# A change to a kernel

A Trainium2 kernel in raw Bass. Each change is traced through the code before it is run; then its result is given, and at the end why.

## The inputs

From the reference program:

~~~python
D_MODEL = 1024
BATCH = 1
SEQ = 1024
DEPTH = 2
N_MIXERS = 2
N_LAYERS_A = (DEPTH + 1) // 2
N_LAYERS_B = DEPTH // 2
CHUNK = 64
EPS = 1e-6
GDN_HEADS = 8
GDN_DK = 128
GDN_DV = 128
GDN_CONV = 4
GDN_QK = GDN_HEADS * GDN_DK
GDN_V = GDN_HEADS * GDN_DV
GDN_QKV = 2 * GDN_QK + GDN_V
GDN_IN = 2 * GDN_QK + 2 * GDN_V + 2 * GDN_HEADS
GLA_HEADS = 4
GLA_DK = D_MODEL // 2 // GLA_HEADS
GLA_DV = D_MODEL // GLA_HEADS
GLA_GATE_RANK = 16
GLA_TAU = 16.0
GLA_K = GLA_HEADS * GLA_DK
GLA_V = GLA_HEADS * GLA_DV
GLA_IN = 2 * GLA_K + 2 * GLA_V + GLA_GATE_RANK
D_FF = 2816
FFN_CONV = 3
kernel_name = "hybrid_gdn_gla_convglu_sandwich"
_drawn_inputs = setup_inputs
def setup_inputs(seed: int = 0) -> dict:
    key = jax.random.key(seed)
    ks = jax.random.split(key, 20)
    f32 = jnp.float32
    nrm = lambda k, shape, scale: jax.random.normal(k, shape, f32) * scale
    gain = lambda k, shape: 1.0 + 0.05 * jax.random.normal(k, shape, f32)
    dt = jnp.exp(jax.random.uniform(ks[4], (N_LAYERS_A, GDN_HEADS), f32,
                                    np.log(1e-3), np.log(1e-1)))
    return {
        "x": jax.random.normal(ks[0], (BATCH, SEQ, D_MODEL), f32),
        "gdn_w_in": nrm(ks[1], (N_LAYERS_A, D_MODEL, GDN_IN), D_MODEL ** -0.5),
        "gdn_conv_w": nrm(ks[2], (N_LAYERS_A, GDN_CONV, GDN_QKV), GDN_CONV ** -0.5),
        "gdn_a_log": jnp.log(jax.random.uniform(ks[3], (N_LAYERS_A, GDN_HEADS), f32, 1.0, 16.0)),
        "gdn_dt_bias": dt + jnp.log(-jnp.expm1(-dt)),
        "gdn_o_norm": gain(ks[5], (N_LAYERS_A, GDN_DV)),
        "gdn_w_out": nrm(ks[6], (N_LAYERS_A, GDN_V, D_MODEL), GDN_V ** -0.5),
        "gla_w_in": nrm(ks[7], (N_LAYERS_B, D_MODEL, GLA_IN), D_MODEL ** -0.5),
        "gla_w_gate_up": nrm(ks[8], (N_LAYERS_B, GLA_GATE_RANK, GLA_K), GLA_GATE_RANK ** -0.5),
        "gla_gate_bias": nrm(ks[9], (N_LAYERS_B, GLA_K), 0.1),
        "gla_o_norm": gain(ks[10], (N_LAYERS_B, GLA_DV)),
        "gla_w_out": nrm(ks[11], (N_LAYERS_B, GLA_V, D_MODEL), GLA_V ** -0.5),
        "mix_pre_norm": gain(ks[12], (DEPTH, D_MODEL)),
        "mix_post_norm": gain(ks[13], (DEPTH, D_MODEL)),
        "ffn_pre_norm": gain(ks[14], (DEPTH, D_MODEL)),
        "ffn_post_norm": gain(ks[15], (DEPTH, D_MODEL)),
        "ffn_w_up": nrm(ks[16], (DEPTH, D_MODEL, 2 * D_FF), D_MODEL ** -0.5),
        "ffn_conv_w": nrm(ks[17], (DEPTH, FFN_CONV, 2 * D_FF), FFN_CONV ** -0.5),
        "ffn_w_down": nrm(ks[18], (DEPTH, D_FF, D_MODEL), D_FF ** -0.5),
    }
def setup_inputs(seed=0):
    import zlib
    import numpy as np
    out = dict(_drawn_inputs(seed))
    spreads = {}
    factors = {}
    for name, (base, spread) in spreads.items():
        noise = np.random.default_rng([zlib.crc32(name.encode()), seed]).standard_normal(out[name].shape)
        drawn = base * np.exp(spread * noise) if base else spread * noise
        out[name] = __import__('jax').numpy.asarray(drawn.astype(out[name].dtype))
    for name, factor in factors.items():
        out[name] = (out[name] * factor).astype(out[name].dtype)
    return out
~~~

## The kernel

This version passes the check below. Parts that the changes do not touch are left out, as marked.

~~~python
from contextlib import ExitStack
import concourse.bass as bass
from concourse import mybir
P = 128
T = 1024
D = 1024
KT = D // P
NT = T // P
HALF = 512
EPS = 1e-6
F32 = mybir.dt.float32
F32R = mybir.dt.float32r
ACT = mybir.ActivationFunctionType
ALU = mybir.AluOpType
AX_X = mybir.AxisListType.X
# ... lines 16 to 30 left out
    def sem(name):
        made.append(ctx.enter_context(nc.semaphore(tag + name)))
        return made[-1]
# ... lines 34 to 44 left out
def ffn(nc, ctx, layer, w_up, conv_w, w_down, x_hi, x_lo, acc):
    sb, ps = buffers(nc, ctx)
    n_ = f"f{layer}_"
    sem = semaphores(nc, ctx, n_)
# ... lines 49 to 64 left out
    s_silu = sem("gate_activated")
# ... lines 66 to 81 left out
    def sync(sp):
# ... lines 83 to 91 left out
        def body(g):
# ... lines 93 to 102 left out
    def gpsimd(pool):
        def split(g, c):
            pool.wait_ge(s_hi, 6 * g + c + 1)
            k = slot(c)
            pool.tensor_tensor(w_lo[k][:, :], raw[k][:, :], w_hi[k][:, :].bitcast(F32), ALU.subtract) \
                .then_inc(s_lo, 1)
        def body(g):
# ... lines 110 to 112 left out
    def scalar(act):
        def high(g, c):
            act.wait_ge(s_raw[slot(c)], 16 * turn(g, c) + 16)
            if isinstance(g, int):
                if c >= RING:
                    act.wait_ge(s_up, c - RING + 1)
            elif c in (3, 4):
                act.wait_ge(s_bank, 2 * NT * g)
            else:
                act.wait_ge(s_up, 4 * g + (0, 1, 2, None, None, 3)[c])
            act.activation(w_hi[slot(c)][:, :], raw[slot(c)][:, :], ACT.Copy).then_inc(s_hi, 1)
        def silu(g, j):
            act.wait_ge(s_conv, 4 * g + 2 * j + 1)
            act.activation(gate[:, :], gate[:, :], ACT.Silu).then_inc(s_silu, 1)
# ... lines 127 to 133 left out
        def body(g):
# ... lines 135 to 152 left out
    def add_down(dve, g, start, stop):
        for b in range(start, stop):
            dve.wait_ge(s_bank, 2 * NT * g + b + 1)
            part = acc[:, b // 2, (b % 2) * HALF:(b % 2 + 1) * HALF]
            dve.tensor_tensor(part, down_ps[b % 4][:, :], part, ALU.add).then_inc(s_free, 1)
    def add_tile(dve, c, s):
        for half in range(2):
            dve.wait_ge(s_bank, 2 * NT * (GROUPS - 1) + 2 * c + half + 1)
            part = acc[:, bass.ds(c, 1), half * HALF:(half + 1) * HALF].rearrange("p a d -> p (a d)")
            dve.tensor_tensor(part, down_ps[2 * s + half][:, :], part, ALU.add).then_inc(s_free, 1)
    def vector(dve):
        def conv(g, k, out, down=None):
# ... lines 165 to 176 left out
            dve.scalar_tensor_tensor(out=out[:, 2:T], in0=src[:, 0:T - 2], scalar=w[:, 0, 0:1],
                                     in1=out[:, 2:T], op0=ALU.mult, op1=ALU.add).then_inc(s_conv, 1)
        def hidden(g, j, down=None):
# ... lines 180 to 183 left out
            dve.wait_ge(s_silu, 2 * g + j + 1)
# ... lines 185 to 194 left out
        def body(g):
# ... lines 196 to 219 left out
    def tensor(pe):
# ... lines 221 to 235 left out
        def body(g):
# ... lines 237 to 249 left out
def token_pass(nc, tag, consts, x_in, x_out, post_gain, pre_gain, x_hi, x_lo, acc=None, lead=None,
               mixed=None, w_out=None):
    ident, eps = consts["ident"], consts["eps"]
    ctx = ExitStack()
    with ctx:
        sb, ps = buffers(nc, ctx)
        n_ = tag + "_"
        sem = semaphores(nc, ctx, n_)
# ... lines 258 to 362 left out
        def _(act):
# ... lines 364 to 368 left out
            def m_deviation(i, s):
# ... lines 370 to 377 left out
                act.activation(std[s][:, 0:1], ss[s][:, 0:1], ACT.Sqrt, scale=1.0 / D,
                               bias=eps[:, 0:1]).then_inc(s_mstd, 1)
            def x_deviation(i, s):
# ... lines 381 to 386 left out
                act.activation(std[1 - s][:, 1:2], ss[1 - s][:, 1:2], ACT.Sqrt, scale=1.0 / D,
                               bias=eps[:, 0:1]).then_inc(s_xstd, 1)
# ... lines 389 to 413 left out
        def split_weight(engine, kt):
            engine.wait_ge(s_whi, kt + 1)
            engine.tensor_tensor(w_lo[:, kt, :], w_raw[kt % 4][:, :], w_hi[:, kt, :].bitcast(F32),
                                 ALU.subtract).then_inc(s_wlo[kt % 2], 1)
        def mixed_low(engine, i, s):
            engine.wait_ge(s_ohi, i * 2 + s + 1)
            engine.tensor_tensor(o_lo[s][:, :, :], o_raw[s][:, :, :], o_hi[s][:, :, :].bitcast(F32),
                                 ALU.subtract).then_inc(s_olo, 1)
        @block.gpsimd
        def _(pool):
            def step(i, s, lags):
# ... lines 425 to 428 left out
                if post_gain is not None and 0 in lags:
                    pool.wait_ge(s_post, i * 2 + s + 1)
                    pool.wait_ge(s_xin[s], 16 * i + 16)
                    pool.tensor_tensor(xn[s][:, :], xn[s][:, :], xt[s][:, :], ALU.add).then_inc(s_xn, 1)
# ... lines 433 to 439 left out
        def _(dve):
            def step(i, s, lags):
# ... lines 442 to 460 left out
                if 2 in lags:
                    at = bass.ds((i * 2 + s - 2) * P, P)
                    dve.wait_ge(s_xhi, i * 2 + s - 1)
                    dve.tensor_tensor(x_lo[:, :, at], turned[s][:, :, :], x_hi[:, :, at].bitcast(F32),
                                      ALU.subtract).then_inc(s_free, 1)
# ... lines 466 to 477 left out
        def _(pe):
# ... lines 479 to 488 left out
            def product(s, half, kt):
# ... lines 490 to 515 left out
def constants(nc, ctx):
# ... lines 517 to 520 left out
    eps = sb("eps", [P, 1])
# ... lines 522 to 548 left out
def first_pass(nc, consts, x_in, pre_gain, x_hi, x_lo):
    ident, eps = consts["ident"], consts["eps"]
    ctx = ExitStack()
    with ctx:
        sb, ps = buffers(nc, ctx)
        sem = semaphores(nc, ctx, "first_")
# ... lines 555 to 579 left out
        def _(act):
            def deviation(c):
# ... lines 582 to 586 left out
                act.activation(std[:, c:c + 1], ss[:, c:c + 1], ACT.Sqrt, scale=1.0 / D,
                               bias=eps[:, 0:1]).then_inc(s_std, 1)
            def high(c):
                act.wait_ge(s_turn, c + 1)
                act.activation(x_hi[:, :, c * P:(c + 1) * P], turned[c % RINGS][:, :, :], ACT.Copy).then_inc(s_hi, 1)
# ... lines 592 to 598 left out
        def _(dve):
# ... lines 600 to 609 left out
            def low(c):
                at = slice(c * P, (c + 1) * P)
                dve.wait_ge(s_hi, c + 1)
                dve.tensor_tensor(x_lo[:, :, at], turned[c % RINGS][:, :, :], x_hi[:, :, at].bitcast(F32),
                                  ALU.subtract).then_inc(s_lo, 1)
# ... lines 615 to 632 left out
GATE_KINDS = 6
G_LOG, G_BETA, G_CUM, G_CUM_EXP, G_TO_END, G_CHUNK = range(GATE_KINDS)
B = 16
# ... lines 636 to 645 left out
def wide(column, n=P):
    return column.unsqueeze(2).to_broadcast([P, column.shape[1], n])
def each(mask, n=NT):
    return mask.unsqueeze(1).to_broadcast([mask.shape[0], n, mask.shape[1]])
def gdn(nc, consts, w_in, w_gates, conv_w, a_log, dt_bias, o_gain, x_hi, x_lo, mixed, cum_rows):
    ident, upper, ones, eps = consts["ident"], consts["upper"], consts["ones"], consts["eps"]
    ctx = ExitStack()
    with ctx:
        sb, ps = buffers(nc, ctx)
        sem = semaphores(nc, ctx, "g_")
# ... lines 656 to 662 left out
        qT, kT, vT = (sb(f"g_{x}T", [P, T]) for x in "qkv")
# ... lines 664 to 669 left out
        decay = chunks("decay")
        from_start = chunks("fromstart")
# ... lines 672 to 679 left out
        columns = sb("g_columns", [P, T])
        cumT = sb("g_cumT", [H * NT, P])
        wTn = chunks("wTn")
        qdT = chunks("qdT")
# ... lines 684 to 688 left out
        hg = sb("g_hg", [P, GATE_KINDS, NT])
# ... lines 690 to 698 left out
        ssk, stdk, rsk, ssq, stdq, rq = (sb(f"g_{x}", [P, NT]) for x in ("ssk", "stdk", "rsk", "ssq", "stdq", "rq"))
# ... lines 700 to 713 left out
        pm = ps("g_pm", [P, T])
# ... lines 715 to 721 left out
        def by_chunk(x, at=0):
            return x[:, at:at + T].rearrange("p (c t) -> p c t", c=NT)
# ... lines 724 to 731 left out
        s_set = sem("pads_set")
        s_a = sem("projection_half_done")
        s_u = sem("projection_half_evicted")
        s_conv, s_silu = sem("conv_done"), sem("conv_activated")
# ... lines 736 to 741 stand in the diff
        s_kk, s_at = sem("key_products_done"), sem("coupling_matrix_made")
        s_near, s_back, s_first = sem("near_blocks_copied"), sem("near_inverse_turned"), sem("near_inverse_spread")
        s_qtok, s_qsq = sem("queries_by_token_in_psum"), sem("query_squares_made")
        s_qss, s_qstd = sem("query_squares_summed"), sem("query_norms_made")
        s_ct, s_m1p, s_m1 = sem("coupling_made"), sem("coupling_product_done"), sem("coupling_product_copied")
        s_x, s_t = sem("join_products_done"), sem("blocks_joined")
        s_g, s_ap = sem("query_key_products_done"), sem("query_key_products_decayed")
        s_vtok, s_vb = sem("values_by_token_in_psum"), sem("values_scaled")
        s_kb, s_kn = sem("keys_decayed_from_start"), sem("keys_decayed_to_end")
        s_qd = sem("queries_decayed")
# ... lines 752 to 758 left out
        def peeled(h):
            return isinstance(h, int) and h == 0
        def final(h):
            return isinstance(h, int) and h == H - 1
# ... lines 763 to 769 left out
        def heads(engine, body, after):
            body(0)
            with engine.Fori(1, H - 1) as h:
                body(h)
            body(H - 1)
            after(H)
        @block.sync
        def _(sp):
# ... lines 778 to 788 left out
            sp.dma_start(rate[:, :], a_log.partition_broadcast(P)).then_inc(s_rates, 16)
            sp.dma_start(dt[:, :], dt_bias.partition_broadcast(P)).then_inc(s_rates, 16)
            sp.dma_start(taps[:, :, :], conv_w).then_inc(s_taps, 16)
# ... lines 792 to 798 stand in the diff
            sp.wait_ge(s_rows, 16)
            load_columns(0)
            def body(h):
                for k in (1, 2) if final(h) else (1, 2, 3, 4):
                    sp.wait_ge(s_lo, begun(h, k - SLOTS))
                    load(h, k)
                    if k == 1 and not final(h):
# ... lines 806 to 808 left out
            heads(sp, body, lambda h: store(h - 1))
            sp.wait_ge(s_ost, 16 * H)
        @block.gpsimd
        def _(pool):
# ... lines 813 to 818 left out
            def split(h, k):
                pool.wait_ge(s_hi, begun(h, k))
                s = slot(k)
                pool.tensor_tensor(w_lo[s][:, :], raw[s][:, :], w_hi[s][:, :].bitcast(F32), ALU.subtract) \
                    .then_inc(s_lo, 1)
            def coupling(h, n):
                if n:
                    pool.wait_ge(s_m1p, 2 * J * h + 2 * n)
                pool.tensor_tensor(cT[:, :, :], aT[:, :, :], each(masks[:, JOINS[n], :]), ALU.mult) \
                    .then_inc(s_ct, 1)
            def near_blocks(h):
                pool.drain()
                pool.wait_ge(s_at, h + 1)
                for q in range(4):
# ... lines 833 to 835 left out
                    ins = pool.tensor_tensor(near[at, :, :], aT[at, :, at], each(ones[at, 0:2 * B]), ALU.mult)
                ins.then_inc(s_near, 1)
                pool.drain()
            def spread(h, i):
                pool.wait_ge(s_back, 2 * h + i + 1)
                pool.tensor_tensor((first, firstT)[i][:, :, :].rearrange("p c (q x) -> p c q x", q=4),
                                   back[i][:, 0, :, :].unsqueeze(2).to_broadcast([P, NT, 4, 2 * B]),
                                   in_quarter[:, :].unsqueeze(1).unsqueeze(3).to_broadcast([P, NT, 4, 2 * B]),
                                   ALU.mult).then_inc(s_first, 1)
            split(0, -1)
            split(0, 0)
# ... lines 847 to 856 stand in the diff
                coupling(h, 2)
                if not peeled(h):
                    pool.wait_ge(s_kdp, 8 * h)
                pool.wait_ge(s_fac, h + 1)
                pool.tensor_tensor(kn[:, :, :], kt[:, :, :], wide(factor_end[:, :]), ALU.mult).then_inc(s_kn, 1)
                pool.wait_ge(s_kc, h + 1)
                pool.tensor_tensor(kb[:, :, :], kt[:, :, :], wide(hg[:, G_CUM_EXP, :]), ALU.mult).then_inc(s_kb, 1)
                if not final(h):
                    split(h, 4)
            heads(pool, body, lambda h: None)
        @block.scalar
        def _(act):
            def high(h, k):
                s = slot(k)
                act.wait_ge(s_raw[s], 16 * (2 * h + (k + 1) // 2) + 16)
                if not (peeled(h) and k < 1):
                    act.wait_ge(s_a, halves(h, k - SLOTS, 1))
                act.activation(w_hi[s][:, :], raw[s][:, :], ACT.Copy).then_inc(s_hi, 1)
            def evict(h, k, half):
                cols = slice(half * HALF, (half + 1) * HALF)
                if k == 0 and not peeled(h):
                    act.wait_ge(s_g, h)
                act.wait_ge(s_a, halves(h, k, half))
                if k == 3 or (final(h) and k == 2):
                    if half == 0 and not peeled(h):
                        act.wait_ge(s_ost, 16 * h)
                    act.activation(zc[:, cols], pa[:, cols], ACT.Silu).then_inc(s_u, 1)
                    return
                out = u[1] if k in (0, 2) else u[0]
                ins = act.activation(out[:, pad + half * HALF:pad + (half + 1) * HALF], pa[:, cols], ACT.Copy)
                if k in (0, 1):
                    row = taps[:, bass.ds(3 * h + 2 * k, 1), :]
                    ins = act.activation((qT, vT)[k][:, cols], pa[:, cols], ACT.Copy, scale=row[:, 0, pad:pad + 1])
                ins.then_inc(s_u, 1)
# ... lines 891 to 903 stand in the diff
                    act.wait_ge(s_ct, J * h)
                act.activation(aT[:, :, :], by_chunk(pm), ACT.Square).then_inc(s_ksq, 1)
                if not peeled(h):
                    act.wait_ge(s_kb, h)
                act.activation(kt[:, :, :], by_chunk(pm), ACT.Copy).then_inc(s_kc, 1)
            def key_deviation(h):
                act.wait_ge(s_kss, h + 1)
                act.activation(stdk[:, :], ssk[:, :], ACT.Sqrt, bias=eps[:, 0:1]).then_inc(s_kstd, 1)
            def scan(h, projects, scans):
                beside = {}
                if projects:
# ... lines 915 to 934 stand in the diff
                act.drain()
            def output_squares(h):
                act.activation(inv[:, :, :], on[:, :, :], ACT.Square).then_inc(s_sqo, 1)
            def output_deviation(h):
                act.wait_ge(s_sso, h + 1)
                act.activation(stdo[:, :], sso[:, :], ACT.Sqrt, scale=1.0 / P, bias=eps[:, 0:1]) \
                    .then_inc(s_stdo, 1)
            def output_norm(h):
                act.wait_ge(s_rso, h + 1)
                for c in range(NT):
                    ins = act.activation(on[:, c, :], on[:, c, :], ACT.Copy, scale=rso[:, c:c + 1])
                ins.then_inc(s_on, 1)
            def m1_copies(h, n):
                for a in range(2):
                    part = slice(4 * a, 4 * a + 4)
                    act.wait_ge(s_m1p, 2 * J * h + 2 * n + a + 1)
                    if n < J - 1:
                        out, psum = m1[:, part, :], by_chunk(pm)[:, part, :]
                    else:
                        out, psum = m1[:, part, 0:P // 2], by_chunk(pm)[:, part, 0:P // 2]
                    act.activation(out, psum, ACT.Copy).then_inc(s_m1, 1)
            def scale_values(h):
                act.wait_ge(s_vtok, h + 1)
                for c in range(NT):
                    ins = act.activation(vb[:, c, :], by_chunk(pm)[:, c, :], ACT.Copy, scale=stdk[:, c:c + 1])
                ins.then_inc(s_vb, 1)
            def prepare(h):
# ... lines 962 to 974 stand in the diff
                m1_copies(h, 2)
# ... lines 976 to 992 stand in the diff
                act.wait_ge(s_gy, 1)
                act.activation(g_den[:, :, :], g_den[:, :, :], ACT.Exp)
                act.activation(g_abs[:, :, :], g_abs[:, :, :], ACT.Exp, scale=-1.0)
                act.drain()
                act.activation(g_abs[:, :, :], g_abs[:, :, :], ACT.Ln, bias=consts["ones"][:, 0:1]).then_inc(s_gx, 1)
                act.wait_ge(s_gr, 1)
                act.activation(gates[:, :, G_CUM_EXP, :], gates[:, :, G_CUM, :], ACT.Exp)
                act.activation(gates[:, :, G_TO_END, :], g_abs[:, :, :], ACT.Exp)
                act.activation(gates[:, :, G_CHUNK, :], total_ps.rearrange("p (h c) -> p h c", h=H), ACT.Exp)
# ... lines 1002 to 1004 left out
            high(0, -1)
            high(0, 0)
            gate_exps()
# ... lines 1008 to 1014 stand in the diff
                scan(h, True, not peeled(h))
                prepare(h)
            heads(act, body, lambda h: (scan(h, False, True), output_copy(h - 1), output_squares(h - 1), output_deviation(h - 1),
                                        output_norm(h - 1)))
        @block.vector
        def _(dve):
# ... lines 1021 to 1035 left out
            def conv_q(h, some):
                conv(qT, u[1], 3 * h, halves(h, 0, 1), some)
# ... lines 1038 to 1042 left out
            def update_state(h, c):
# ... lines 1044 to 1048 left out
                else:
                    dve.scalar_tensor_tensor(out=state[:, :], in0=state[:, :], scalar=chunk_decay[:, c:c + 1],
                                             in1=added, op0=ALU.mult, op1=ALU.add).then_inc(s_state, 1)
            def start_head(h):
                dve.drain()
# ... lines 1054 to 1073 stand in the diff
                dve.tensor_reduce(out=ssk[:, :], in_=aT[:, :, :], axis=AX_X, op=ALU.add).then_inc(s_kss, 1)
            def key_factors(h):
                dve.wait_ge(s_kstd, h + 1)
                dve.reciprocal(rsk[:, :], stdk[:, :])
                dve.drain()
                dve.tensor_tensor(factor[:, :], rsk[:, :], rsk[:, :], ALU.mult)
                dve.drain()
                dve.tensor_tensor(factor[:, :], factor[:, :], hg[:, G_BETA, :], ALU.mult)
                dve.drain()
                if not peeled(h):
                    dve.wait_ge(s_kn, h)
                dve.tensor_tensor(factor_end[:, :], factor[:, :], hg[:, G_TO_END, :], ALU.mult).then_inc(s_fac, 1)
                dve.tensor_tensor(decay[:, :, :], decay[:, :, :], wide(factor[:, :]), ALU.mult)
            def coupling_matrix(h):
                dve.drain()
                dve.wait_ge(s_kk, h + 1)
                dve.tensor_tensor(aT[:, :, :], by_chunk(pm), decay[:, :, :], ALU.mult).then_inc(s_at, 1)
# ... lines 1091 to 1095 left out
            def near_turned(h):
                dve.drain()
                dve.wait_ge(s_near, h + 1)
                columns = near[:, :, :].rearrange("p c (b i) -> p i (c b)", b=2)
# ... lines 1100 to 1107 left out
            def near_rows(h, some):
                a, x = eights(lane_a), eights(lane_x)
                for r in some:
                    product = wide_row[:, 0:2 * r * r].rearrange("p (b m j) -> p b m j", b=2, m=r)
# ... lines 1112 to 1116 left out
            def near_joined(h, second):
# ... lines 1118 to 1120 left out
                product = wide_row[:, :].rearrange("p (i m j) -> p i m j", i=n, m=n)
                def rows(m):
                    return m.unsqueeze(2).to_broadcast([P, n, n, n])
                def columns(m):
                    return m.rearrange("p j m -> p m j").unsqueeze(1).to_broadcast([P, n, n, n])
                dve.drain()
                if not second:
                    dve.tensor_tensor(product, rows(a[:, n:B, 0:n]), columns(x[:, 0:n, 0:n]), ALU.mult)
                    dve.drain()
                    dve.tensor_reduce(out=y, in_=product, axis=AX_X, op=ALU.add)
# ... lines 1131 to 1137 stand in the diff
                    held = (wide_row, rowsT)[i][:, :].rearrange("p (m half i) -> p m half i", half=2, i=B)
                    for half in range(2):
                        dve.tensor_scalar(held[:, :, half, :], source, in_half[:, half:half + 1], None, ALU.mult)
                dve.drain()
                if not peeled(h):
                    dve.wait_ge(s_first, 2 * h)
                for i in range(2):
                    dve.transpose(back[i][:, :, :, :].rearrange("p d c (b m) -> p m (c b) d", b=2),
                                  (wide_row, rowsT)[i][:, :].rearrange("p (m e) -> p m e", m=B)).then_inc(s_back, 1)
            def scan(h, projects, scans):
                beside = {}
                if projects:
                    beside = {0: lambda: coupling_matrix(h),
# ... lines 1151 to 1163 stand in the diff
                    if n in beside:
                        beside[n]()
            def output_sums(h):
                dve.wait_ge(s_sqo, h + 1)
                dve.tensor_reduce(out=sso[:, :], in_=inv[:, :, :], axis=AX_X, op=ALU.add)
                dve.drain()
                dve.tensor_tensor(sso[:, :], sso[:, :], rq[:, :], ALU.mult)
                dve.drain()
                dve.tensor_tensor(sso[:, :], sso[:, :], rq[:, :], ALU.mult).then_inc(s_sso, 1)
            def output_norm(h):
                dve.wait_ge(s_stdo, h + 1)
                dve.reciprocal(rso[:, :], stdo[:, :])
                dve.drain()
                dve.tensor_tensor(rso[:, :], rso[:, :], rq[:, :], ALU.mult).then_inc(s_rso, 1)
# ... lines 1178 to 1181 left out
            def join(h, n):
                for a in range(2):
# ... lines 1184 to 1187 left out
                    if n == J - 1:
                        low, high = slice(0, P // 2), slice(P // 2, P)
                        dve.tensor_tensor(invT[low, part, high], invT[low, part, high], x[low, 1, :, high],
                                          ALU.subtract).then_inc(s_t, 1)
                        continue
# ... lines 1193 to 1204 stand in the diff
                conv_v(h, (1,))
# ... lines 1206 to 1218 stand in the diff
                if not final(h):
                    key_chain(h + 1)
            def lane_sets():
                dve.tensor_reduce(out=in_half[:, 0:1], in_=masks[:, 1, :], axis=AX_X, op=ALU.add)
                dve.tensor_reduce(out=in_quarter[:, :], in_=ident[:, :].rearrange("p (q x) -> p q x", q=4),
                                  axis=AX_X, op=ALU.add)
# ... lines 1225 to 1227 left out
                dve.tensor_scalar(in_half[:, 1:2], in_half[:, 0:1], -1.0, 1.0, ALU.mult, ALU.add)
            def make_gates():
                dve.wait_ge(s_gwhi, 1)
                dve.tensor_tensor(gate_lo[:, :, :], gate_raw[:, :, :], gate_hi[:, :, :].bitcast(F32),
                                  ALU.subtract).then_inc(s_gwlo, 1)
# ... lines 1233 to 1252 left out
                dve.reciprocal(gates[:, :, G_BETA, :], g_den[:, :, :])
                dve.wait_ge(s_gc, 1)
                dve.tensor_copy(gates[:, :, G_CUM, :], cum_ps.rearrange("p (h c) -> p h c", h=H))
                dve.tensor_copy(g_y[:, :, :], cum_ps.rearrange("p (h c) -> p h c", h=H)).then_inc(s_cum, 1)
                dve.drain()
                dve.tensor_tensor(g_abs[:, :, :], total_ps.rearrange("p (h c) -> p h c", h=H),
                                  gates[:, :, G_CUM, :], ALU.subtract).then_inc(s_gr, 1)
                dve.wait_ge(s_cumTp, 1)
                dve.tensor_copy(cumT[:, :], cumT_ps).then_inc(s_cumT, 1)
                dve.wait_ge(s_gates, 1)
            make_gates()
# ... lines 1264 to 1274 stand in the diff
            def fill(h, *some):
                for n in some:
                    if final(h) and n >= 24:
                        return
                    k, half, part = n // 8, n // 4 % 2, n % 4
                    s = slot(k)
                    cols = slice(half * HALF, (half + 1) * HALF)
                    if part == 0:
                        pe.wait_ge(s_lo, begun(h, k))
                        if not (peeled(h) and n < 0):
                            pe.wait_ge(s_u, halves(h, k, half) - 2)
                    for kt_ in range(part * KT // 4, (part + 1) * KT // 4):
                        f = slice(kt_ * P, (kt_ + 1) * P)
                        last = product3(pe, pa[:, cols], w_hi[s][:, f], w_lo[s][:, f], x_hi[:, kt_, cols],
                                        x_lo[:, kt_, cols], kt_ == 0, kt_ == KT - 1)
                    if part == 3:
                        last.then_inc(s_a, 1)
            def scan_value(h, c):
# ... lines 1293 to 1300 left out
                pe.matmul(out, wTn[:, c, :], state[:, :], start=False, stop=True).then_inc(s_vnp, 1)
# ... lines 1302 to 1317 left out
            def keys_by_token(h):
                pe.wait_ge(s_silu, 3 * h + 1)
                if not peeled(h):
                    pe.wait_ge(s_wn, h)
                turn(by_chunk(kT)).then_inc(s_ktok, 1)
            def key_products(h):
                pe.wait_ge(s_kc, h + 1)
                for c in range(NT):
                    at = slice(c * P, (c + 1) * P)
                    last = pe.matmul(pm[:, at], kT[:, at], kT[:, at], start=True, stop=True)
# ... lines 1328 to 1339 stand in the diff
                last.then_inc(s_g, 1)
            def values_by_token(h):
                pe.wait_ge(s_silu, 3 * h + 3)
                pe.wait_ge(s_ap, h + 1)
                turn(by_chunk(vT)).then_inc(s_vtok, 1)
            low, high = slice(0, P // 2), slice(P // 2, P)
# ... lines 1346 to 1373 left out
            def w_product(h):
# ... lines 1375 to 1377 left out
                for c in range(NT):
                    last = pe.matmul(pm[:, c * P:(c + 1) * P], kb[:, c, :], invT[:, c, :], start=True, stop=True)
                last.then_inc(s_w, 1)
            def prepare(h):
                def some(*fills):
                    if not peeled(h):
                        fill(h, *fills)
# ... lines 1385 to 1391 stand in the diff
                    pe.wait_ge(s_oc, h)
                joined(h, 0)
                some(17, 18)
# ... lines 1395 to 1401 left out
                joined(h, 1)
                some(21, 22)
                coupled(h, 2)
# ... lines 1405 to 1419 stand in the diff
                pe.wait_ge(s_gwlo, 1)
                token_logits(pe, logitsT_ps, x_hi, x_lo, gate_hi, gate_lo).then_inc(s_lp, 1)
            def gates_turned():
# ... lines 1423 to 1435 left out
            def first_scan():
                gate_logits()
                fill(0, -8, -7)
                gates_turned()
                fill(0, -6, -5, -4, -3)
                decays_summed()
                fill(0, -2, -1)
                decay_rows()
                fill(0, *range(0, 6))
                keys_by_token(0)
# ... lines 1446 to 1459 stand in the diff
                    first_scan()
                else:
                    scan(h)
                prepare(h)
# ... lines 1464 to 1468 left out
            heads(pe, body, after)
# ... lines 1470 to 1475 left out
def gla(nc, consts, w_in, w_small, w_up, bias, o_gain, x_hi, x_lo, mixed):
    ident, eps, masks = consts["ident"], consts["eps"], consts["masks"]
# ... lines 1478 to 1482 left out
    with ctx:
        sb, ps = buffers(nc, ctx)
        sem = semaphores(nc, ctx, "l_")
# ... lines 1486 to 1497 left out
        qT, kT, bh, attn, tmp, qd, kd = (sb("l_" + x, [P, T]) for x in ("qT", "kT", "bh", "attn", "tmp", "qd", "kd"))
# ... lines 1499 to 1508 left out
        pm = ps("l_pm", [P, T])
        pt = ps("l_pt", [P, 2 * T])
        lowT_ps = pm[0:GLA_RANK, :]
        def by_chunk(x):
            return x[:, :].rearrange("p (c t) -> p c t", c=NT)
# ... lines 1514 to 1533 left out
        def peeled(h):
            return isinstance(h, int) and h == 0
        block = ctx.enter_context(nc.Block())
        def heads(engine, body, after):
            body(0)
            with engine.Fori(1, H) as h:
                body(h)
            after(H)
        @block.sync
        def _(sp):
# ... lines 1544 to 1555 left out
            sp.dma_start(b[:, :], bias).then_inc(s_in, 16)
            sp.dma_start(gain[:, :], o_gain).then_inc(s_in, 16)
            def body(h):
# ... lines 1559 to 1567 left out
        def _(pool):
            def split(h, k):
                pool.wait_ge(s_hi, GLA_TILES * h + k + 1)
                s = k % SLOTS
                pool.tensor_tensor(w_lo[s][:, :], raw[s][:, :], w_hi[s][:, :].bitcast(F32), ALU.subtract) \
                    .then_inc(s_lo, 1)
            def body(h):
# ... lines 1575 to 1580 left out
        def _(act):
            def high(h, k):
                act.wait_ge(s_raw[k % SLOTS], 16 * (3 * h + k // 2) + 16)
                if not (peeled(h) and k < SLOTS):
                    act.wait_ge(s_a, HALVES * h + 2 * (k - SLOTS) + 2)
                act.activation(w_hi[k % SLOTS][:, :], raw[k % SLOTS][:, :], ACT.Copy).then_inc(s_hi, 1)
            def evict(h, n):
                act.wait_ge(s_a, HALVES * h + n + 1)
                cols = slice(n % 2 * HALF, (n % 2 + 1) * HALF)
                out = (qT, kT, *vT, *r)[n // 2]
                act.activation(out[:, cols], pa[:, cols], ACT.Copy,
                               scale=float(GLA_DK) ** -0.5 if n < 2 else 1.0).then_inc(s_u, 1)
                if n % 2:
                    high(h, n // 2 + SLOTS)
# ... lines 1595 to 1626 left out
            def prepare(h):
# ... lines 1628 to 1641 left out
                act.activation(kt[:, :, :], by_chunk(pm), ACT.Copy).then_inc(s_kt, 1)
# ... lines 1643 to 1650 left out
            def body(h):
# ... lines 1652 to 1657 left out
        def _(dve):
            def update_state(h, c):
# ... lines 1660 to 1666 left out
                dve.scalar_tensor_tensor(out=out[:, :], in0=state[c % 2][:, :], scalar=cd[:, c:c + 1], in1=psum,
                                         op0=ALU.mult, op1=ALU.add).then_inc(s_state, 1)
            def gate_biased(h, half):
# ... lines 1670 to 1672 left out
                dve.tensor_scalar(y[:, cols], pa[:, cols], b[:, bass.ds(h, 1)], None, ALU.add).then_inc(s_y, 1)
# ... lines 1674 to 1687 left out
            def level_exponent(h, n):
# ... lines 1689 to 1693 left out
                dve.tensor_tensor(ex[n % 2][:, :].rearrange("p (b t) -> p b t", t=2 * s), blocks, middle,
                                  ALU.subtract).then_inc(s_sub, 1)
# ... lines 1696 to 1714 left out
            def output_sums(h):
                dve.wait_ge(s_sqo, h + 1)
                dve.tensor_reduce(out=sso[:, :], in_=on[:, :, :], axis=AX_X, op=ALU.add).then_inc(s_sso, 1)
            def output_norm(h):
                dve.wait_ge(s_stdo, h + 1)
                dve.reciprocal(rso[:, :], stdo[:, :])
                dve.drain()
                dve.tensor_tensor(on[:, :, :], pt[:, :].rearrange("p (c d) -> p c d", c=NT),
                                  wide(rso[:, :], GLA_DV), ALU.mult).then_inc(s_on, 1)
# ... lines 1724 to 1754 left out
            def prepare(h):
# ... lines 1756 to 1785 left out
            def body(h):
# ... lines 1787 to 1796 left out
        def _(pe):
# ... lines 1798 to 1816 left out
            def scan_chunk(h, c):
# ... lines 1818 to 1830 left out
                pe.matmul(out, by_chunk(attn)[:, c, :], v[:, c, :], start=c == 0, stop=True).then_inc(s_o, 1)
# ... lines 1832 to 1880 left out
            def prepare(h):
                for m in range(N + 1):
                    level_product(h, m)
                    if m == 2 and not peeled(h):
                        output_turn(h - 1)
                    if m == N - 1:
                        if not peeled(h):
                            pe.wait_ge(s_og, 2 * h)
                        pe.wait_ge(s_u, HALVES * h + 8)
                        for j in range(2):
                            last = turn(pt[:, :].rearrange("p (c d) -> p c d", c=NT)[:, :, j * P:(j + 1) * P],
                                        by_chunk(vT[j]))
                        last.then_inc(s_vp, 1)
                    project_half(h, 4 + m)
                pe.wait_ge(s_qk, h + 1)
                pe.wait_ge(s_lacc, M * h + M)
                turn(by_chunk(pm), by_chunk(kd)).then_inc(s_ktp, 1)
            def body(h):
# ... lines 1899 to 1989 left out
~~~

## The check

Each version is built for the chip and then run in the instruction-level simulator with its race detector on. The run must end, and the outputs must be finite and agree with the reference within bounds. A version can fail by a data race, a semaphore race, a deadlock, NaN or inf, wrong values, a read of memory that it has not written, or a refusal by the build. The simulator fills memory that was never written with NaN and refuses most reads of bytes that still belong to an earlier tile.

## Change 1, to the kernel above

~~~diff
--- before.py
+++ after.py
@@ -736,6 +736,7 @@
         s_cum, s_cumTp, s_cumT = sem("decay_sums_copied"), sem("decay_rows_in_psum"), sem("decay_rows_copied")
         s_rows, s_col = sem("decay_rows_stored"), sem("decay_by_columns_loaded")
         s_rso = sem("output_factors_made")
+        s_inverted, s_fsx = sem("near_blocks_inverted"), sem("decay_from_start_made")
         s_dm, s_dx = sem("decay_exponent_made"), sem("decay_exps_made")
         s_ktok, s_ksq, s_kc = sem("keys_by_token_in_psum"), sem("key_squares_made"), sem("keys_copied")
         s_kss, s_kstd, s_fac = sem("key_squares_summed"), sem("key_norms_made"), sem("key_factors_made")
@@ -792,7 +793,7 @@
             sp.dma_start(gain[:, :], o_gain).then_inc(s_taps, 16)
             def load_columns(h):
                 if not peeled(h):
-                    sp.wait_ge(s_dx, 2 * h)
+                    sp.wait_ge(s_dx, h)
                 sp.dma_start(columns[:, :], cum_rows[bass.ds(h, 1), :].partition_broadcast(P)).then_inc(s_col, 16)
             sp.wait_ge(s_cumT, 1)
             sp.dma_start(cum_rows.rearrange("h (c t) -> (h c) t", c=NT), cumT[:, :]).then_inc(s_rows, 16)
@@ -847,10 +848,14 @@
             def body(h):
                 split(h, 1)
                 near_blocks(h)
+                if peeled(h):
+                    split(h, 2)
+                pool.wait_ge(s_inverted, h + 1)
+                coupling(h, 0)
                 spread(h, 0)
                 spread(h, 1)
-                coupling(h, 0)
-                split(h, 2)
+                if not peeled(h):
+                    split(h, 2)
                 if not final(h):
                     split(h, 3)
                 coupling(h, 1)
@@ -891,13 +896,16 @@
             def silu(x, count):
                 act.wait_ge(s_conv, count)
                 act.activation(x[:, :], x[:, :], ACT.Silu).then_inc(s_silu, 1)
-            def decay_exps(h):
+            def from_start_exp(h):
+                act.wait_ge(s_col, 16 * h + 16)
+                if not peeled(h):
+                    act.wait_ge(s_qd, h)
+                act.activation(from_start[:, :, :], by_chunk(columns), ACT.Exp).then_inc(s_fsx, 1)
+            def decay_exp(h):
+                if not peeled(h):
+                    act.wait_ge(s_ap, h)
                 act.wait_ge(s_dm, h + 1)
-                act.activation(decay[:, :, :], decay[:, :, :], ACT.Exp).then_inc(s_dx, 1)
-                act.wait_ge(s_col, 16 * h + 16)
-                if not peeled(h):
-                    act.wait_ge(s_qd, h)
-                act.activation(from_start[:, :, :], by_chunk(columns), ACT.Exp).then_inc(s_dx, 1)
+                act.activation(decay[:, :, :], by_chunk(columns), ACT.Exp).then_inc(s_dx, 1)
             def key_squares(h):
                 act.wait_ge(s_ktok, h + 1)
                 if not peeled(h):
@@ -915,20 +923,21 @@
                     beside = {0: lambda: high(h, 1),
                               1: lambda: evict(h, 0, 0),
                               3: lambda: (evict(h, 0, 1), high(h, 2)),
-                              5: lambda: evict(h, 1, 0),
-                              6: lambda: silu(qT, 3 * h + 2)}
+                              5: lambda: evict(h, 1, 0)}
                 for n in range(NT):
                     if scans:
                         act.wait_ge(s_vnp, 8 * (h - 1) + n + 1)
                         act.activation(vn[n % 2][:, :], pt[:, T:T + P], ACT.Copy).then_inc(s_vn, 1)
+                    if n == 0 and projects and not peeled(h):
+                        evict(h - 1, 3, 1)
                     if n in beside:
                         beside[n]()
-                if projects:
-                    act.wait_ge(s_qtok, h + 1)
-                    act.activation(wTn[:, :, :], by_chunk(pm), ACT.Square).then_inc(s_qsq, 1)
-                    evict(h, 1, 1)
-                    if not final(h):
-                        high(h, 3)
+            def query_squares(h):
+                act.wait_ge(s_qtok, h + 1)
+                act.activation(wTn[:, :, :], by_chunk(pm), ACT.Square).then_inc(s_qsq, 1)
+            def query_deviation(h):
+                act.wait_ge(s_qss, h + 1)
+                act.activation(stdq[:, :], ssq[:, :], ACT.Sqrt, bias=eps[:, 0:1]).then_inc(s_qstd, 1)
             def output_copy(h):
                 act.wait_ge(s_kdp, 8 * h + 8)
                 act.activation(on[:, :, :], by_chunk(pt), ACT.Copy).then_inc(s_oc, 1)
@@ -962,13 +971,14 @@
                 if not peeled(h):
                     output_copy(h - 1)
                 m1_copies(h, 0)
+                evict(h, 1, 1)
+                if not final(h):
+                    high(h, 3)
                 if not peeled(h):
                     output_squares(h - 1)
-                act.wait_ge(s_qss, h + 1)
-                act.activation(stdq[:, :], ssq[:, :], ACT.Sqrt, bias=eps[:, 0:1]).then_inc(s_qstd, 1)
-                if not peeled(h):
                     output_deviation(h - 1)
                     output_norm(h - 1)
+                silu(qT, 3 * h + 2)
                 evict(h, 2, 0)
                 m1_copies(h, 1)
                 silu(vT, 3 * h + 3)
@@ -976,17 +986,20 @@
                 evict(h, 2, 1)
                 if not final(h):
                     high(h, 4)
+                query_squares(h)
+                if not final(h):
+                    from_start_exp(h + 1)
                 scale_values(h)
                 if not final(h):
+                    decay_exp(h + 1)
                     evict(h, 3, 0)
                     silu(kT, 3 * h + 4)
                 act.wait_ge(s_w, h + 1)
                 act.activation(wTn[:, :, :], by_chunk(pm), ACT.Copy, scale=-1.0).then_inc(s_wn, 1)
                 if not final(h):
                     key_squares(h + 1)
-                    decay_exps(h + 1)
                     key_deviation(h + 1)
-                    evict(h, 3, 1)
+                query_deviation(h)
             def gate_exps():
                 act.wait_ge(s_rates, 32)
                 act.activation(rate[:, :], rate[:, :], ACT.Exp)
@@ -1008,7 +1021,8 @@
             evict(0, -1, 0)
             evict(0, -1, 1)
             silu(kT, 1)
-            decay_exps(0)
+            from_start_exp(0)
+            decay_exp(0)
             key_squares(0)
             key_deviation(0)
             def body(h):
@@ -1054,20 +1068,18 @@
                 if not peeled(h):
                     dve.wait_ge(s_kb, h)
                 dve.tensor_copy(hg[:, :, :].unsqueeze(1), gates[:, bass.ds(h, 1), :, :])
+            def key_chain(h):
+                mask_decay(h)
+                key_sums(h)
+                key_factors(h)
             def head_decay(h):
                 dve.drain()
-                dve.wait_ge(s_col, 16 * h + 16)
-                dve.tensor_tensor(decay[:, :, :], by_chunk(columns), wide(hg[:, G_CUM, :]), ALU.subtract)
-                dve.drain()
-                dve.tensor_scalar(decay[:, :, :], decay[:, :, :], 0.0, None, ALU.min).then_inc(s_dm, 1)
-            def key_chain(h):
-                start_head(h)
-                head_decay(h)
-                key_sums(h)
-                mask_decay(h)
-                key_factors(h)
+                dve.wait_ge(s_fsx, h + 1)
+                dve.tensor_tensor(by_chunk(columns), by_chunk(columns), wide(hg[:, G_CUM, :]), ALU.subtract)
+                dve.drain()
+                dve.tensor_scalar(columns[:, :], columns[:, :], 0.0, None, ALU.min).then_inc(s_dm, 1)
             def mask_decay(h):
-                dve.wait_ge(s_dx, 2 * h + 1)
+                dve.wait_ge(s_dx, h + 1)
                 dve.tensor_tensor(decay[:, :, :], decay[:, :, :], each(upper[:, :]), ALU.mult)
             def key_sums(h):
                 dve.wait_ge(s_ksq, h + 1)
@@ -1131,7 +1143,8 @@
                 else:
                     dve.tensor_tensor(product, rows(x[:, n:B, n:B]), columns(y), ALU.mult)
                     dve.drain()
-                    dve.tensor_reduce(out=x[:, n:B, 0:n], in_=product, axis=AX_X, op=ALU.add, negate=True)
+                    dve.tensor_reduce(out=x[:, n:B, 0:n], in_=product, axis=AX_X, op=ALU.add, negate=True) \
+                        .then_inc(s_inverted, 1)
             def near_back(h):
                 dve.drain()
                 for i, source in enumerate((square(lane_x).rearrange("p i m -> p m i"), square(lane_x))):
@@ -1151,13 +1164,12 @@
                               1: lambda: near_turned(h),
                               2: lambda: near_rows(h, range(1, 7)),
                               3: lambda: (near_rows(h, (7,)), near_joined(h, False)),
-                              4: lambda: (near_joined(h, True), conv_q(h, (1,))),
-                              5: lambda: near_back(h),
+                              4: lambda: (near_joined(h, True), near_back(h)),
+                              5: lambda: conv_q(h, (1,)),
                               6: lambda: conv_q(h, (2, 3))}
                     if peeled(h):
                         beside[0] = lambda: (coupling_matrix(h), conv_q(h, (1, 2, 3)))
-                        beside[4] = lambda: near_joined(h, True)
-                        del beside[6]
+                        del beside[5], beside[6]
                 for n in range(NT):
                     if scans and n < NT - 1:
                         update_state(h - 1, n)
@@ -1193,12 +1205,19 @@
                     was, wasT = (inv, invT) if n else (first, firstT)
                     dve.tensor_tensor(inv[:, part, :], was[:, part, :], x[:, 0], ALU.subtract)
                     dve.tensor_tensor(invT[:, part, :], wasT[:, part, :], x[:, 1], ALU.subtract).then_inc(s_t, 1)
-            def prepare(h):
+            def query_sums(h):
                 dve.wait_ge(s_qsq, h + 1)
                 dve.tensor_reduce(out=ssq[:, :], in_=wTn[:, :, :], axis=AX_X, op=ALU.add).then_inc(s_qss, 1)
-                if not peeled(h):
+            def query_factors(h):
+                dve.wait_ge(s_qstd, h + 1)
+                dve.reciprocal(rq[:, :], stdq[:, :])
+                dve.drain()
+                dve.tensor_scalar(rq[:, :], rq[:, :], float(P) ** -0.5, None, ALU.mult)
+                dve.drain()
+            def prepare(h):
+                if not peeled(h):
+                    query_factors(h - 1)
                     output_sums(h - 1)
-                dve.tensor_tensor(qdT[:, :, :], by_chunk(qT), from_start[:, :, :], ALU.mult).then_inc(s_qd, 1)
                 join(h, 0)
                 if not peeled(h):
                     output_norm(h - 1)
@@ -1206,13 +1225,15 @@
                 if not peeled(h):
                     output_gate(h - 1)
                 conv_v(h, (2, 3))
-                dve.wait_ge(s_qstd, h + 1)
-                dve.reciprocal(rq[:, :], stdq[:, :])
-                dve.drain()
-                dve.tensor_scalar(rq[:, :], rq[:, :], float(P) ** -0.5, None, ALU.mult)
+                dve.wait_ge(s_silu, 3 * h + 2)
+                dve.tensor_tensor(qdT[:, :, :], by_chunk(qT), from_start[:, :, :], ALU.mult).then_inc(s_qd, 1)
                 dve.tensor_copy(chunk_decay[:, :], hg[:, G_CHUNK, :])
                 join(h, 1)
                 join(h, 2)
+                query_sums(h)
+                if not final(h):
+                    start_head(h + 1)
+                    head_decay(h + 1)
                 dve.wait_ge(s_g, h + 1)
                 dve.tensor_tensor(attn[:, :, :], by_chunk(pm), decay[:, :, :], ALU.mult).then_inc(s_ap, 1)
                 conv_next_k(h, range(GDN_TAPS))
@@ -1264,11 +1285,13 @@
             dve.wait_ge(s_taps, 32)
             dve.wait_ge(s_set, 1)
             conv(kT, u[0], 1, halves(0, -1, 1), range(GDN_TAPS))
+            start_head(0)
+            head_decay(0)
             key_chain(0)
             def body(h):
                 scan(h, True, not peeled(h))
                 prepare(h)
-            heads(dve, body, lambda h: (scan(h, False, True), output_sums(h - 1), output_norm(h - 1),
+            heads(dve, body, lambda h: (scan(h, False, True), query_factors(h - 1), output_sums(h - 1), output_norm(h - 1),
                                         output_gate(h - 1)))
         @block.tensor
         def _(pe):
@@ -1328,12 +1351,12 @@
                 last.then_inc(s_kk, 1)
             def queries_by_token(h):
                 pe.wait_ge(s_silu, 3 * h + 2)
-                pe.wait_ge(s_at, h + 1)
                 turn(by_chunk(qT)).then_inc(s_qtok, 1)
             def output_turn(h):
                 pe.wait_ge(s_on, h + 1)
                 turn(on).then_inc(s_oT, 1)
             def query_key_products(h):
+                pe.wait_ge(s_qsq, h + 1)
                 for c in range(NT):
                     at = slice(c * P, (c + 1) * P)
                     last = pe.matmul(pm[:, at], kT[:, at], qT[:, at], start=True, stop=True)
@@ -1385,7 +1408,7 @@
                 if peeled(h):
                     fill(h, *range(16, 24))
                 pe.wait_ge(s_first, 2 * h + 2)
-                pe.wait_ge(s_qsq, h + 1)
+                pe.wait_ge(s_at, h + 1)
                 coupled(h, 0)
                 some(16)
                 if not peeled(h):
@@ -1405,15 +1428,17 @@
                 some(23)
                 joined(h, 2)
                 fill(h, 24)
+                queries_by_token(h)
+                fill(h, 25)
                 query_key_products(h)
-                fill(h, 25)
+                fill(h, 26)
                 values_by_token(h)
-                fill(h, 26, 27)
+                fill(h, 27, 28)
                 w_product(h)
-                fill(h, 28)
+                fill(h, 29)
                 if not final(h):
                     keys_by_token(h + 1)
-                    fill(h, 29, 30)
+                    fill(h, 30)
                     key_products(h + 1)
                     fill(h, 31)
             def gate_logits():
@@ -1446,14 +1471,11 @@
                 fill(0, 6, 7)
                 key_products(0)
                 fill(0, *range(8, 16))
-                queries_by_token(0)
             def scan(h):
                 for c in range(NT):
                     scan_value(h - 1, c)
                     fill(h, 2 * c)
                     scan_output(h - 1, c)
-                    if c == NT - 1:
-                        queries_by_token(h)
                     fill(h, 2 * c + 1)
             def body(h):
                 if peeled(h):
~~~

### Trace

1. The hunks in order.
 - Two semaphores are added, `s_inverted` and `s_fsx`.
 - sync: `load_columns(h)` waits `s_dx >= h` instead of `2 * h`; buffer `columns`.
 - gpsimd: `coupling(h, 0)` (cT) moves before the spreads, behind `s_inverted`; `split(h, 2)` comes early when peeled.
 - scalar: `decay_exps` splits into `from_start_exp` (from_start, s_fsx) and `decay_exp` (columns to decay, s_dx).
 - scalar scan: `silu(qT)`, `evict(h, 1, 1)`, `high(h, 3)` and the query squares leave; `evict(h - 1, 3, 1)` enters at n == 0.
 - scalar prepare: `evict(h, 1, 1)` and `high(h, 3)` go after `m1_copies(h, 0)`; silu(qT), squares, exps and deviation are re-placed. Start: two exp calls.
 - vector: `head_decay` works in place in `columns`; `key_chain` shrinks; `s_inverted` is incremented; the scan slots shift; the query sums and factors, qdT and `start_head` move in prepare.
 - tensor: `queries_by_token` leaves the scan for prepare (pm); the wait on `s_at` moves from it to where `s_qsq` stood, and the wait on `s_qsq` moves to `query_key_products`; fills 25 to 31 shift.

2. `columns` for head 0. `from_start_exp(0)` waits `s_col >= 16` and reads `columns`, with s_fsx becoming 1. DVE `head_decay(0)` waits `s_fsx >= 1`, subtracts in place, drains, takes the minimum, with s_dm 1. `decay_exp(0)` waits `s_dm >= 1`, writes `decay`, with s_dx 1. `load_columns(1)` waits `s_dx >= 1`, so its DMA write follows the last read of head 0. For a middle head, h = 4, the load waits s_dx >= 4, meaning `decay_exp(3)` is done. No overlap there.

3. `decay` for head h + 1: can the exp overwrite head h's decay while `attn` is being made? `decay_exp(h + 1)` waits `s_ap >= h + 1`, which the `attn` multiply of head h increments. DVE's `coupling_matrix(h)` read comes earlier on the DVE queue, with drains between. Closed by `act.wait_ge(s_ap, h)`.

4. `from_start` and qdT. `from_start_exp(h + 1)` waits `s_qd >= h + 1`, incremented by the qdT multiply, which waits `s_silu >= 3 * h + 2`. On ACT, `silu(qT, 3 * h + 2)` needs only s_conv, incremented in the DVE scan, so no cycle arises from this pair. The next `evict(h + 1, 0, 0)` overwrites qT after ACT has itself waited for that s_qd, and `s_g` covers PE's read.

5. `hg`: `start_head(h + 1)` waits `s_kb >= h + 1`. The DVE reads of head h's hg, in `head_decay`, the factors and the `chunk_decay` copy, come before it in DVE order, and `start_head` opens with a drain. Pool reaches `kb` after `coupling(h, 2)`, which needs s_m1p from PE, with DVE's join(h, 2) already issued. It closes.

6. GpSimd: `pool.wait_ge(s_inverted, h + 1)` for h = 0. DVE increments it in `near_joined(h, True)`, slot 4 of the scan, which needs `s_near` from `near_blocks(0)`, issued before the wait. For the peeled head `split(0, 2)` now stands before the wait; it needs `high(0, 2)`, in ACT's slot 3 behind `evict(0, 0, 1)`. PE's first_scan supplies that half from tiles 0. No wait there depends on Pool's later work. Closes.

7. Eviction counts, head 0. `evict` waits `s_a >= halves(h, k, half)`, and `fill` increments s_a once per half (`part == 3`). The definition of `halves` is left out, but these uses fix it: tile -1 gives 1 and 2, tile 0 gives 3 and 4, tile 1 gives 5 and 6, tile 2 gives 7 and 8. A larger value would make an evict wait for a half that is not filled yet, a smaller one would read it early. s_u is incremented once per evict.
 ACT before the body: `evict(0, -1, 0)`, `evict(0, -1, 1)`, s_u = 2. ACT scan(0): slot 1 `evict(0, 0, 0)` gives 3, slot 3 `evict(0, 0, 1)` gives 4, slot 5 `evict(0, 1, 0)` gives 5. The added `evict(h - 1, 3, 1)` is skipped when peeled. The scan ends with s_u = 5, since the removed block held `evict(h, 1, 1)`.

8. Where does ACT go next in head 0? `prepare(0)`: `output_copy` is skipped, then `m1_copies(h, 0)`, then the moved `evict(h, 1, 1)`. The first copy waits `s_m1p >= 2 * J * 0 + 0 + 0 + 1` = 1. The sixth eviction is behind that wait in ACT's own stream.

9. Who increments s_m1p to 1? It is "coupling_product_done"; Pool's `coupling(h, n)` waits `2 * J * h + 2 * n`, so each PE `coupled(h, n)` contributes two. The body of `coupled` is left out, but no printed PE call before `coupled(0, 0)` is of that kind: first_scan prints gate work, fills, `keys_by_token(0)`, `key_products(0)` and `fill(0, *range(8, 16))`, and nothing after it now that `queries_by_token(0)` is removed.

10. What does PE do before `coupled(0, 0)`? `prepare(0)` begins:
 `if peeled(h): fill(h, *range(16, 24))`
 then the waits on s_first and s_at, then `coupled(h, 0)`.
 Trip n = 16: k = 2, half = 0, part = 0; waits `s_u >= 7 - 2` = 5, met. Trips 17 to 19 have no s_u wait; the seventh s_a arrives. Trip n = 20: k = 2, half = 20 // 4 % 2 = 1, part = 0; waits `s_u >= 8 - 2` = 6. s_u is 5.

11. Can another route raise s_u to 6? Only `evict` increments it, and the sixth evict is `evict(0, 1, 1)`, behind `m1_copies(0, 0)`. That waits for s_m1p = 1, which follows PE's fill 20. PE waits on ACT and ACT waits on PE. Each engine's wait blocks its own instruction stream, so neither passes. Before the change, `evict(h, 1, 1)` stood at the end of ACT's scan, before m1_copies, giving s_u = 6 in time. Its `s_qtok` predecessor was fed by first_scan. The cycle is therefore made by the move.

12. Do later heads share it? There `some(16)`, `some(17, 18)` follow `coupled(h, 0)`, so tile 20 comes after the coupled product and ACT can pass. Only the peeled head puts all eight fills first, but it is executed first and every run meets it.

13. Other places, briefly. `query_squares` writes wTn after the scan that reads it has ended, and `query_key_products` waits `s_qsq` before overwriting pm. `rq` is now made in `query_factors(h - 1)` before its use in output_sums. `stdq` of head h is written at the end of prepare(h), and its reader waits `s_qstd`. Whether the join operands share pm with `queries_by_token` rests on omitted lines, and it lies after the stop in any case.

14. Weighing. The accesses traced before head 0's prepare (columns, decay, from_start, Pool's new order) are ordered, so no earlier race stands out. The certain fault is the circular wait: PE at fill 20 on `s_u >= 6`, ACT at `m1_copies(0, 0)` on `s_m1p >= 1`. It does not depend on timing. The forecast is a deadlock in the first head.

Verdict before the run: it deadlocks (chance of passing: 3 in 100).

### Result

The version deadlocked.

~~~text
DeadlockException: Deadlock detected!
simulate(): machine quiescent with 52 timeline(s) still parked — deadlock:
  core 0 I-10107: parked on SemWait { wait: SyncWait { sync_type: semaphore, id: 118, ant_name: Some("g_w_low"), wait_mode: sem_ge_reg, wait_value: None, wait_reg: Some("SP_tmp_373") }, receive_overhead_ns: 0 }
  core 0 I-1179: parked on SemWait { wait: SyncWait { sync_type: semaphore, id: 166, ant_name: Some("g_join_products_done"), wait_mode: sem_ge_imm, wait_value: Some(1), wait_reg: None }, receive_overhead_ns: 7 }
  core 0 I-1992: parked on SemWait { wait: SyncWait { sync_type: semaphore, id: 135, ant_name: Some("g_projection_half_evicted"), wait_mode: sem_ge_imm, wait_value: Some(6), wait_reg: None }, receive_overhead_ns: 29 }
[cut]
~~~

## Trying a fix

Steps 8 to 11 found it: I-1992 is PE's fill 20, parked on `g_projection_half_evicted` at 6; I-1179, on `g_join_products_done` at 1, is DVE's join, starved behind it. Head 0 needs its sixth eviction before `m1_copies(0, 0)`; later heads can keep the moved order.

~~~diff
--- before.py
+++ after.py
@@ -971,6 +971,9 @@
                 if not peeled(h):
                     output_copy(h - 1)
+                if peeled(h):
+                    evict(h, 1, 1)
                 m1_copies(h, 0)
-                evict(h, 1, 1)
+                if not peeled(h):
+                    evict(h, 1, 1)
                 if not final(h):
                     high(h, 3)
~~~

In head 0 `evict(0, 1, 1)` then waits only for `s_a` at 6, which `fill(0, *range(8, 16))` supplies, so fill 20 sees `s_u` at 6 and PE reaches `coupled(0, 0)`. Each head still makes eight evictions in tile order. `high(0, 3)` stays behind the copies, and tile 2 does not need it. The remaining risk is a fault later in prepare that the deadlock hid, mainly where `pm` and `wTn` are reused through omitted lines; the printed waits appear to cover both. Chance of passing: 85 in 100.

The patched version passed the check.

The pass confirms that head 0's cycle is gone; the patched version was not run on a chip. The patch cures the fault and gives up one thing: in head 0 `evict(h, 1, 1)` no longer moves behind `m1_copies(h, 0)`. "Each head still makes eight evictions" is false: the last head makes six of its own, since `if not final(h):` guards `evict(h, 3, 0)` and the scan after it, without `projects`, skips `evict(h - 1, 3, 1)`; head 0 makes ten, with the two of tile -1 before its body. Calling I-1179 "DVE's join" is likely, but rests on left-out lines. The message names no engine for I-1179 and I-1992: that I-1992 is PE's fill 20 agrees with its value of 6 and the printed code, and ACT's wait on `s_m1p` is not in the printed part of the message.

## Why change 1 failed

The rule comes from the code: each engine's own stream stops at its wait, so an increment may not stand behind a wait that can be met only once another engine has passed its own wait for that increment. A chip would hang too (not run): the Trainium skill's page on debugging hangs lists unsatisfiable semaphore waits as a cause.

The trace in hindsight. The forecast was right, and steps 10 and 11 decided it. Two side remarks are false. Step 1 says that fills 25 to 31 shift, but only 25, 26, 28 and 29 move across one of the calls between the fills: 27 stays between `values_by_token(h)` and `w_product(h)`, 30 between `keys_by_token(h + 1)` and `key_products(h + 1)`, and 31 after the latter. Step 5 says "with DVE's join(h, 2) already issued"; Pool's `coupling(h, 2)` waits only for `s_m1p` >= 2 * J * h + 4, so it follows the second coupled product and fixes nothing about `join(h, 2)`. That step's conclusion stands on the drain that opens `start_head`, behind those reads in DVE order, and the `s_kb` wait. Steps 7 and 9 rested on the left-out bodies of `halves` and `coupled`; the value in the message supports the first, and the pass of the patched version fits the second. The `pm` doubt of step 13 met no complaint in the simulator.

To carry over. When an increment moves behind another wait on the same engine, check that the work which meets that wait does not itself come after a wait for the increment. Check it separately for each head whose order differs, such as the peeled first head here, where PE issues all eight fills before the product that the new wait needs.
